# A change to a kernel

A Trainium2 kernel in raw Bass. Each change is traced through the code before it is run; then its result is given, and at the end why.

## The inputs

From the reference program:

~~~python
D_MODEL = 1024
BATCH = 1
SEQ = 1024
DEPTH = 1
DEC_BATCH = 8
DEC_SEQ = 1
PAST_LEN = 1024
PAGE_SIZE = 128
CHUNK = 128
A_GROUPS = 8
A_GROUP_DIM = 64
A_WIDTH = A_GROUPS * A_GROUP_DIM
HEAD_DIM = 64
HEADS_PER_GROUP = 4
DILATION_GROUPS = ((128, 1), (512, 4), (2048, 16))
N_DGROUPS = len(DILATION_GROUPS)
B_QK_WIDTH = N_DGROUPS * HEADS_PER_GROUP * HEAD_DIM
B_OUT_WIDTH = HEADS_PER_GROUP * HEAD_DIM
ROPE_THETA = 10000.0
IN_SPLITS = (A_WIDTH, 2 * A_WIDTH, 2 * A_WIDTH + B_QK_WIDTH, 2 * A_WIDTH + 2 * B_QK_WIDTH,
             2 * A_WIDTH + 3 * B_QK_WIDTH, 2 * A_WIDTH + 3 * B_QK_WIDTH + D_MODEL)
IN_WIDTH = 2 * A_WIDTH + 3 * B_QK_WIDTH + 2 * D_MODEL
N_EXPERT_GROUPS = 4
EXPERTS_PER_GROUP = 8
N_EXPERTS = N_EXPERT_GROUPS * EXPERTS_PER_GROUP
TOP_K = 2
D_EXPERT = 512
MOE_BLOCK = 128
EPS = 1e-6
kernel_name = 'gated_gmlp_dilated_swa_hiermoe_step'
~~~

The reference program's inputs, by name, type and shape:

~~~text
x_prompt: float32 [1, 1024, 1024]
x_sample: float32 [8, 1, 1024]
cache_kv_g0: float32 [1, 8, 128, 2, 4, 64]
cache_kv_g1: float32 [1, 8, 512, 2, 4, 64]
cache_kv_g2: float32 [1, 8, 1024, 2, 4, 64]
norm1_g: float32 [1, 1024]
w_in: float32 [1, 1024, 5376]
b_in: float32 [1, 5376]
a_ln_g: float32 [1, 512]
a_ln_b: float32 [1, 512]
w_spatial: float32 [1, 8, 128, 128]
b_spatial: float32 [1, 8, 128]
w_a_proj: float32 [1, 512, 1024]
w_b_proj: float32 [1, 256, 1024]
w_o: float32 [1, 1024, 1024]
norm2_g: float32 [1, 1024]
w_group_router: float32 [1, 1024, 4]
b_group_router: float32 [1, 4]
w_expert_router: float32 [1, 1024, 32]
b_expert_router: float32 [1, 32]
w_gate: float32 [1, 32, 1024, 512]
w_up: float32 [1, 32, 1024, 512]
w_down: float32 [1, 32, 512, 1024]
final_norm_g: float32 [1024]
~~~

## The kernel

This version passes the check below. Parts that the changes do not touch are left out, as marked.

~~~python
from contextlib import ExitStack, contextmanager
import numpy as np
import concourse.bass as bass
from concourse import mybir
from concourse.alu_op_type import AluOpType as ALU
ACT = mybir.ActivationFunctionType
F32 = mybir.dt.float32
F32R = mybir.dt.float32r
I32 = mybir.dt.int32
X = mybir.AxisListType.X
P = 128
D = 1024
KD = D // P
SEQ = 1024
NS = 8
TOK = SEQ + NS
NT = SEQ // P
TILES = NT + 1
PAST = 1024
AW = 512
NG = 3
# ... lines 22 to 25 left out
H = 4
DH = 64
HW = H * DH
# ... lines 29 to 31 left out
NE = 32
# ... lines 33 to 39 left out
CW = 256
# ... lines 41 to 44 left out
ZW = COL_GB + D
CHUNKS = []
for _g in range(NG):
    CHUNKS += [("v", _g, COL_V + _g * HW), ("q", _g, COL_Q + _g * HW), ("k", _g, COL_K + _g * HW)]
    if _g < 2:
        CHUNKS.append(("va", _g, COL_VA + _g * CW))
CHUNKS += [("u", i, COL_U + i * CW) for i in range(2)]
NC1 = len(CHUNKS)
for _i in range(4):
    CHUNKS += [("ga", _i, COL_GA + _i * CW), ("gb", _i, COL_GB + _i * CW)]
NCH = len(CHUNKS)
TC = 344
NTC = TOK // TC
STEPS = []
# ... lines 59 to 67 stand in the diff
ATT = [(g, j) for g in range(NG) for j in range(NT)]
ATT_AT = [FIRST_STEP[4 * g + 3] + 1 + j for g, j in ATT]
AT_STEP = {s: a for a, s in enumerate(ATT_AT)}
def rows(t):
    return P if t < NT else NS
def has_prev(g, j):
# ... lines 74 to 88 stand in the diff
    if g == 1:
        return ap.rearrange("(f p r) c -> p r f c", p=P, r=4)
    return ap.rearrange("(p r) c -> p r c", r=NT)
# ... lines 92 to 96 left out
    return ap.rearrange("(i r) c -> r i c", r=NT)[t]
def keeps(g, t):
    return t < NT and t * P >= SEQ - KEEP[g]
# ... lines 100 to 105 stand in the diff
        front = []
        def sem(name):
            front.append(nc.alloc_semaphore(name))
            return front[-1]
        def sem_b(name):
            return ctx.enter_context(nc.semaphore(name))
        def scratch(name, shape, dt=F32):
            return nc.dram_tensor(name, shape, dt, kind="Internal").ap()
        att_d = scratch("att_records", (NG, TOK, AR))
        v_d = scratch("v_rows", (NG, SEQ, HW))
        new_d = scratch("sample_qkv", (NG * 3, NS, HW))
# ... lines 117 to 123 left out
        class Region:
            def __init__(self, at, end=top):
                self.at, self.end = at, end
            def __call__(self, name, shape, dt=F32):
                size = int(np.prod(shape[1:])) * 4
                t = nc.alloc_sbuf_tensor_at(name, shape, dt, offset=self.at)
                self.at += (size + 31) // 32 * 32
                assert self.at <= self.end, (name, self.at, self.end)
                return t
        keep = Region(base)
        ident = keep("ident", [P, P])
# ... lines 135 to 138 left out
        bcol = keep("bias_columns", [P, ZW // P])
# ... lines 140 to 145 left out
        hh = r0("h_T_hi", [P, KD, TOK], F32R)
        hl = r0("h_T_lo", [P, KD, TOK], F32R)
# ... lines 148 to 153 left out
        def bank(i):
            return psum[:, i, :]
        def chain_of(eng, s):
            n = [0]
            def link(ins):
                n[0] += 1
                ins.then_inc(s, 1)
                eng.wait_ge(s, n[0])
            return link
# ... lines 163 to 167 left out
        kv_p = [out[2 + g].rearrange("l b s two h e -> (l b s) two (h e)") for g in range(NG)]
        kv_s = [out[5 + g].rearrange("l b s two h e -> (l b s) two (h e)") for g in range(NG)]
        v_chunk = out[8].rearrange("l b s c -> (l b s) c")
        r1 = Region(r1_at)
        va = r1("va", [P, TILES, AW])
# ... lines 173 to 193 stand in the diff
        rx = Region(r1_at, u_at)
        junk = rx("square_junk", [P, D])
        brows = rx("bias_rows", [ZW // P, P])
# ... lines 197 to 200 left out
        s_bcol = sem("bias_columns_ready")
# ... lines 202 to 209 left out
        s_b = [sem(f"bias_chunk_in{i}") for i in range(2)]
        s_cs = sem("cos_sin_in")
        s_wh = sem("w_hi_ready")
        s_wl = sem("w_lo_ready")
# ... lines 214 to 223 stand in the diff
        s_ln = sem("va_moments_ready")
        s_sc = sem("scores_ready")
        s_sb = sem("scores_masked")
# ... lines 227 to 230 left out
        s_pTb = sem("prob_T_half1")
        s_pv = sem("values_weighted")
        s_rec = sem("record_ready")
# ... lines 234 to 263 stand in the diff
            return n // 4 + 1
        with nc.Block() as block:
            @block.sync
            def _(sp):
# ... lines 268 to 270 left out
                    sp.dma_start(xin[0:rows(t), t % 3, :], x_rows[t]).then_inc(s_x[t % 3], 16)
                def load_chunk(c):
                    kind, _, col = CHUNKS[c]
# ... lines 274 to 282 stand in the diff
                sp.dma_start(g1row[:], a["norm1_g"][0].partition_broadcast(P)).then_inc(s_const, 16)
                sp.dma_start(ident[:], a["c_ident"]).then_inc(s_const, 16)
                sp.dma_start(brows[:], a["b_in"][0].rearrange("(j p) -> j p", p=P)).then_inc(s_const, 16)
                load_x(1)
# ... lines 287 to 321 stand in the diff
                    if g:
                        sp.wait_ge(s_pv, NT * g)
                    dst = vg[:].rearrange("p (r f) c -> p r f c", f=2) if g == 1 else vg[:]
                    sp.dma_start(dst, gather_rows(v_d[g], g)).then_inc(s_vg, 16)
                def store_record(n):
                    g, j = ATT[n]
                    sp.wait_ge(s_rec, n + 1)
                    sp.dma_start(perm_rows(att_d[g, 0:SEQ], g, j), rec[:, n % 4, :]) \
                      .then_inc(s_recd[n % 4], 16)
                for i in range(NSTEP + 3):
                    if i + 3 < TILES:
                        load_x(i + 3)
                    c = STEPS[i][0] if i < NSTEP else None
                    if i < NSTEP and i == FIRST_STEP[c]:
                        if 1 <= c and c + 1 <= NC1:
                            load_chunk(c + 1)
# ... lines 338 to 380 stand in the diff
                    r = rows(t)
                    act.wait_ge(s_hT, t + 1)
                    for half in range(2):
                        src = bank(3 + 2 * (t % 2) + half).rearrange("p (k q) -> p k q", k=4)[:, :, 0:r]
                        nc.scalar.copy(hh[:, 4 * half:4 * half + 4, t * P:t * P + r], src).then_inc(s_hh, 1)
                def norm_root(t):
# ... lines 387 to 393 left out
                    nc.scalar.activation(ss[0:r, t:t + 1], ss[0:r, t:t + 1], ACT.Sqrt, scale=1.0 / D,
                                         bias=eps[0:r, :]).then_inc(s_sq, 1)
# ... lines 396 to 400 left out
                nc.scalar.copy(bcol[:], bank(0)[:, 0:ZW // P]).then_inc(s_bcol, 1)
                def split_hi(c):
                    act.wait_ge(s_w[c % 2], 16 * (c // 2 + 1))
                    if c >= 2:
                        act.wait_ge(s_pj, FIRST_STEP[c - 1])
# ... lines 406 to 413 left out
                for i in range(NSTEP + 3):
# ... lines 415 to 418 left out
                    if i < NSTEP and i == SPLIT_AT[STEPS[i][0]]:
                        split_hi(STEPS[i][0] + 1)
                    if i < NSTEP and CHUNKS[STEPS[i][0]][0] == "u":
# ... lines 422 to 440 stand in the diff
                        nc.scalar.copy(probT[:, 0:H, :].rearrange("p a q -> p (a q)"), bank(5)).then_inc(s_pTa, 1)
                    if i in AT_STEP:
# ... lines 443 to 446 left out
                        for h in range(H):
                            e = nc.scalar.activation(prob[:, h, k0:2 * P], prob[:, h, k0:2 * P], ACT.Exp,
                                                     bias=rec[:, b % 4, HW + h:HW + h + 1],
                                                     accum_out=rec[:, b % 4, HW + H + h:HW + H + h + 1])
                        e.then_inc(s_ex, 1)
                    if i >= 1 and i - 1 < NSTEP and CHUNKS[STEPS[i - 1][0]][0] == "va":
                        c, t, _ = STEPS[i - 1]
                        half = va[0:rows(t), t, CHUNKS[c][1] * CW:(CHUNKS[c][1] + 1) * CW]
                        act.wait_ge(s_z, DPOS[i - 1] + 1)
                        nc.scalar.activation(half, half, ACT.Gelu_apprx_tanh).then_inc(s_gelu, 1)
            @block.vector
            def _(dve):
# ... lines 459 to 477 left out
                def norm_rows(t):
# ... lines 479 to 484 left out
                    nc.vector.scalar_tensor_tensor(xr, xr, rs, g1row[0:r, :], ALU.mult, ALU.mult).then_inc(s_hn, 1)
# ... lines 486 to 492 left out
                for i in range(NSTEP + 3):
                    if i + 3 < TILES:
                        norm_rows(i + 3)
                    if i < NSTEP and i == SPLIT_AT[STEPS[i][0]]:
                        split_lo(STEPS[i][0] + 1)
                    if i in DPOS:
                        c, t, _ = STEPS[i]
# ... lines 500 to 528 stand in the diff
                        nc.vector.tensor_copy(rec[:, b % 4, 0:HW], bank(7)[:, 0:HW]).then_inc(s_rec, 1)
                    if i >= 1 and i - 1 in AT_STEP:
                        b = AT_STEP[i - 1]
# ... lines 532 to 535 left out
                    if i in AT_STEP:
# ... lines 537 to 547 left out
                        for pair in range(2):
                            src = bank(3 + pair).rearrange("p (h k) -> p h k", h=2)[:, :, k0:2 * P]
                            nc.vector.scalar_tensor_tensor(
                                prob[:, pair:H:2, k0:2 * P], src, SCALE,
                                m.to_broadcast([P, 2, 2 * P - k0]), ALU.mult, ALU.add).then_inc(s_sb, 1)
# ... lines 553 to 564 left out
            def _(pe):
                pe.wait_ge(s_const, 16 * 3)
                nc.tensor.transpose(bank(0)[:, 0:ZW // P], brows[:], ident[0:ZW // P, 0:ZW // P]).then_inc(s_bT, 1)
                def norm_T(t):
# ... lines 569 to 572 left out
                    for k in range(KD):
                        dst = bank(3 + 2 * (t % 2) + k // 4)[:, (k % 4) * P:(k % 4) * P + r]
# ... lines 575 to 583 left out
                def project(i):
                    c, t, j = STEPS[i]
                    kind, g, _ = CHUNKS[c]
                    if i < TILES:
                        pe.wait_ge(s_hl, 2 * (i + 1))
                    if i == 0:
                        pe.wait_ge(s_bcol, 1)
                    if i == FIRST_STEP[c]:
# ... lines 592 to 594 left out
                    for k in range(KD):
                        H_, L_ = wh[:, c % 2, k], wl[:, c % 2, k]
                        if kind == "u":
                            dst = bank(i % 2)[:, 0:TC]
# ... lines 599 to 604 stand in the diff
                            trio = ((xs[0], H_), (xs[0], L_), (xs[1], H_))
                        for n, (st, mv) in enumerate(trio):
                            m = nc.tensor.matmul(dst, st, mv, start=(k == 0 and n == 0),
                                                 stop=(k == KD - 1 and n == 2))
                    m.then_inc(s_pj, 1)
                for i in range(NSTEP + 3):
                    if i < NSTEP:
# ... lines 612 to 625 stand in the diff
                        g, j = ATT[b]
                        pe.wait_ge(s_pTa, b + 1)
                        if j == 0:
# ... lines 629 to 641 left out
                    if i >= 1 and i - 1 in AT_STEP:
# ... lines 643 to 649 left out
                        for h in range(H):
                            m = nc.tensor.transpose(bank(5)[:, h * P:(h + 1) * P], prob[:, h, P:2 * P], ident[:])
                            if has_prev(g, j):
                                m = nc.tensor.transpose(bank(6)[:, h * P:(h + 1) * P], prob[:, h, 0:P], ident[:])
                        m.then_inc(s_pT, 1)
                    if i in AT_STEP:
# ... lines 656 to 662 stand in the diff
                            hp = slice(DH * (h % 2), DH * (h % 2) + DH)
                            keys = kT[hp, h // 2, j * P - P + k0:(j + 1) * P]
                            m = nc.tensor.matmul(bank(3 + h % 2)[:, (h // 2) * 2 * P + k0:(h // 2 + 1) * 2 * P],
                                                 qT[hp, h // 2, j * P:(j + 1) * P], keys, start=True, stop=True)
                        m.then_inc(s_sc, 1)
        kc = Region(r1b_at)("cached_kv", [P, NS, 2 * HW])
        e_at = r1b_at + 4 * TOK * 4
        sal = nc.alloc_sbuf_tensor_at("s_a_T_lo", [P, 4, TOK], F32R, offset=u_at)
# ... lines 671 to 810 left out
        def gate_logits(act, steps):
            for s in steps:
# ... lines 813 to 816 left out
                nc.scalar.copy(glo[:, f % 2, j * TC:(j + 1) * TC], gate_bank(s)).then_inc(s_gl, 1)
# ... lines 818 to 826 left out
        def unit_hi(act, u):
# ... lines 828 to 830 left out
            nc.scalar.copy(abh[:, u % 2, 0:proj_k(u)], abr[:, 0:proj_k(u)]).then_inc(s_abh, 1)
# ... lines 832 to 839 left out
        with nc.Block() as block:
            @block.sync
            def _(sp):
                sp.dma_start(wsp[:], a["w_spatial"][0].rearrange("g t s -> t g s")).then_inc(s_mc, 16)
                sp.dma_start(causal[:], a["c_causal_T"]).then_inc(s_mc, 16)
                sp.dma_start(lng[:], a["a_ln_g"][0].partition_broadcast(P)).then_inc(s_mc, 16)
                sp.dma_start(lnb[:], a["a_ln_b"][0].partition_broadcast(P)).then_inc(s_mc, 16)
                bs = a["b_spatial"][0].rearrange("(m two) t -> two m t", two=2)
                for two in range(2):
                    sp.dma_start(bsb[64 * two:64 * two + 64], bs[two].partition_broadcast(64)).then_inc(s_mc, 16)
                with nc.allow_non_contiguous_dma(reason="eight single elements each"):
                    sp.dma_start(w00[:], a["w_spatial"][0, :, 0, 0:1].rearrange("g o -> o g")[0]
                                 .partition_broadcast(NS)).then_inc(s_mc, 16)
                    sp.dma_start(b00[:], a["b_spatial"][0, :, 0:1].rearrange("g o -> o g")[0]
                                 .partition_broadcast(NS)).then_inc(s_mc, 16)
                caches = [a[f"cache_kv_g{g}"][0].rearrange("b (s d) two h e -> s b d (two h e)", d=d)[:, :, 0, :]
                          for g, d in enumerate(DIL)]
                def load_group(g):
# ... lines 858 to 860 left out
                    sp.dma_start(qb[:].rearrange("p b c -> p (b c)"),
                                 new_d[3 * g].rearrange("b c -> (b c)").partition_broadcast(P)).then_inc(s_qb, 16)
# ... lines 863 to 866 left out
                def load_wo(c):
                    if c >= 2:
                        sp.wait_ge(s_wol, c - 1)
                    sp.dma_start(raw[:, c % 2], wo_v[:, :, c * CW:(c + 1) * CW]).then_inc(s_wo[c % 2], 16)
# ... lines 871 to 874 left out
                sp.dma_start(v_chunk, va[0:NS, NT, :]).then_inc(s_vno, 16)
                load_gate_chunk(sp, 4)
                sp.wait_ge(s_vno, 16)
                for g in range(NG):
# ... lines 879 to 881 left out
                    for h in range(H):
                        sp.dma_start(att_d[g, SEQ:TOK, h * DH:(h + 1) * DH],
                                     us[h:h + 1, :, h * DH:(h + 1) * DH]).then_inc(s_uso, 16)
# ... lines 885 to 889 left out
                sp.wait_ge(s_uso, 16 * 6 * NG)
# ... lines 891 to 907 left out
            @block.gpsimd
            def _(pool):
                pool.wait_ge(s_mc, 16 * 8)
                for t in range(TILES):
# ... lines 912 to 918 stand in the diff
                        pool.wait_ge(s_oc, t - 1)
                    pool.dma_start(cmb[:, t % 2], att_d[:, t * P:(t + 1) * P, :].rearrange("g t c -> t g c")) \
                        .then_inc(s_cm[t % 2], 16)
                pool.wait_ge(s_sa, TILES)
                for t in range(NT):
                    load_records(t)
                    if t == 4:
                        pool.wait_ge(s_ss, NG)
                        pool.dma_start(new[:], new_d.rearrange("n b c -> b n c")).then_inc(s_new, 16)
                pool.wait_ge(s_uso, 16 * 6 * NG)
                for n in range(2):
                    pool.dma_start(st6[:, n, 0:NG, :], stat_d[:, n].rearrange("g (b h) -> b g h", h=H)) \
                        .then_inc(s_scu, 16)
                pool.wait_ge(s_oc, NT - 1)
                pool.dma_start(cmb[0:NS, 0, :, 0:HW], att_d[:, SEQ:TOK, 0:HW].rearrange("g b c -> b g c")) \
                    .then_inc(s_scu, 16)
            @block.scalar
            def _(act):
                nc.scalar.activation(mv[:, 0:NT, 1], mv[:, 0:NT, 1], ACT.Sqrt, bias=eps[:]).then_inc(s_sd, 1)
                nc.scalar.activation(mv[0:NS, NT, 1:2], mv[0:NS, NT, 1:2], ACT.Sqrt,
                                     bias=eps[0:NS, :]).then_inc(s_sd, 1)
# ... lines 940 to 982 left out
                for half in range(2):
                    nc.scalar.copy(sah[:, 2 * half:2 * half + 2, :], uT[:, 2 * half:2 * half + 2, :]).then_inc(s_sah, 1)
                    gate_logits(act, LAST[1 + half:2 + half])
                gate_logits(act, LAST[3:])
                def wo_hi(c):
                    act.wait_ge(s_wo[c % 2], 16 * (c // 2 + 1))
                    nc.scalar.copy(woh[:, c], raw[:, c % 2]).then_inc(s_woh, 1)
                for s, (u, n, j) in enumerate(GS):
# ... lines 991 to 997 left out
                    nc.scalar.activation(x_, x_, ACT.Sigmoid, bias=bcol[:, f:f + 1]).then_inc(s_sg, 1)
            @block.vector
            def _(dve):
# ... lines 1001 to 1005 left out
                for t in range(TILES):
                    r = rows(t)
                    nc.vector.tensor_scalar(va[0:r, t, :], va[0:r, t, :], mv[0:r, t, 0:1], mv[0:r, t, 1:2],
                                            ALU.subtract, ALU.mult).then_inc(s_nv, 1)
                split_lo_chunk(dve, 1)
                dve.wait_ge(s_mc, 16 * 8)
                for half in range(2):
                    dve.wait_ge(s_wsT, half + 1)
                    nc.vector.tensor_tensor(wsT[:, 4 * half:4 * half + 4, :],
                                            bank(6 + half).rearrange("p (g t) -> p g t", g=4),
                                            causal[:].unsqueeze(1).to_broadcast([P, 4, P]),
                                            ALU.mult).then_inc(s_wsm, 1)
# ... lines 1018 to 1063 left out
                def combine(t):
# ... lines 1065 to 1104 left out
                    else:
                        link(red)
                        vs = new[:].rearrange("p (g w) c -> p g w c", g=NG)
                        for g in range(NG):
# ... lines 1109 to 1111 left out
                            add = nc.vector.tensor_tensor(ocm[0:NS, :], ocm[0:NS, :], vs[:, g, 2, :], ALU.add)
# ... lines 1113 to 1145 left out
                for s, (u, n, j) in enumerate(GS):
# ... lines 1147 to 1150 left out
                    dst = mrg[:, 2 * (u // 2) + n, j * TC:(j + 1) * TC]
# ... lines 1152 to 1164 left out
            def _(pe):
# ... lines 1166 to 1173 left out
                for t in range(NT):
# ... lines 1175 to 1177 left out
                    for g in range(8):
                        dst = bank(t % 2)[64 * (g % 2):64 * (g % 2) + 64, (g // 2) * P:(g // 2 + 1) * P]
# ... lines 1180 to 1436 left out
        with nc.Block() as block:
            @block.sync
            def _(sp):
# ... lines 1440 to 1504 left out
            def _(pool):
                for buf in (1, 0):
                    pool.wait_ge(s_wop, TILES - buf)
                    pool.memset(xg[:, buf], 0.0).then_inc(s_xz, 1)
                pool.wait_ge(s_xz, 2)
                for i in range(2):
                    pool.wait_ge(s_h2o[i], 16 * len(range(i, TILES, 2)))
                pool.wait_ge(s_tb, 1)
                count = pool.alloc_register("awaited_count")
                def gather(b, buf):
                    if later(b, 2):
                        pool.wait_ge(s_xT, b - 1)
                    if later(b, 1):
                        pool.wait_ge(s_xg, 16 * b)
                    if later(b, 2):
                        nc.gpsimd.tensor_copy(idx[:], tab[:, bass.ds(b, 1)]).then_inc(s_ix, 1)
                        pool.reg_mov(count, b - 1)
                        pool.wait_ge(s_ix, 1)
                        pool.wait_ge(s_ix, count)
                    pool.indirect_dma_start(xg[:, buf], None, h2_d[:, :],
                                            bass.IndirectOffsetOnAxis(ap=idx[:] if later(b, 2) else tab[:, b:b + 1],
                                                                      axis=0),
                                            bounds_check=TOK - 1, oob_is_err=False).then_inc(s_xg, 16)
                def scatter(b):
                    if later(b, 1):
                        pool.wait_ge(s_yo, 16 * b)
                    nc.gpsimd.tensor_copy(odx[:], tab[:, bass.ds(b + NBMAX, 1)]).then_inc(s_ox, 1)
                    pool.reg_mov(count, b + 1)
                    pool.wait_ge(s_ox, 1)
                    pool.wait_ge(s_ox, count)
                    pool.reg_mov(count, 2 * b + 2)
                    pool.wait_ge(s_ox, 1)
                    pool.wait_ge(s_y, count)
                    pool.indirect_dma_start(ys_d[:, :], bass.IndirectOffsetOnAxis(ap=odx[:], axis=0),
                                            yb[:], None, bounds_check=2 * TOK - 1,
                                            oob_is_err=False).then_inc(s_yo, 16)
                def body(b, even, odd):
                    gather(b + 1, 1 - odd)
                    if later(b, 2):
                        scatter(b - 2)
                gather(0, 0)
                last2 = over_blocks(pool, body)
                scatter(last2)
                scatter(last2 + 1)
                pool.wait_ge(s_xg, 16 * last2 + 48)
                pool.wait_ge(s_yo, 16 * last2 + 32)
            @block.scalar
            def _(act):
# ... lines 1553 to 1557 left out
                def root(t):
# ... lines 1559 to 1563 left out
                    nc.scalar.activation(ss[0:r, t:t + 1], ss[0:r, t:t + 1], ACT.Sqrt, scale=1.0 / D,
                                         bias=eps[0:r, :]).then_inc(s_sq5, 1)
# ... lines 1566 to 1645 left out
                for i, t in enumerate(ORDER):
# ... lines 1647 to 1656 left out
                    nc.scalar.activation(ss[0:r, t:t + 1], ss[0:r, t:t + 1], ACT.Sqrt, scale=1.0 / D,
                                         bias=eps[0:r, :]).then_inc(s_sq8, 1)
            @block.vector
            def _(dve):
# ... lines 1661 to 1883 left out
            def _(pe):
# ... lines 1885 to 1915 left out
                def ranks(t):
                    dst = rank_bank(t)[:, 0:NE]
# ... lines 1918 to 1998 left out
                def down(b, halves=range(2), last=False):
# ... lines 2000 to 2005 left out
                    for u in halves:
# ... lines 2007 to 2010 left out
                        at = u if last else 4 + u
# ... lines 2012 to 2037 left out
                for n, t in enumerate(BY_PE):
# ... lines 2039 to 2042 left out
                    for half in range(2):
                        cols = slice(512 * half, 512 * half + 512)
                        dst = bank(2 * (n % 2) + half)
# ... lines 2046 to 2095 left out
~~~

## The check

Each version is built for the chip and then run in the instruction-level simulator with its race detector on. The run must end, and the outputs must be finite and agree with the reference within bounds. A version can fail by a data race, a semaphore race, a deadlock, NaN or inf, wrong values, a read of memory that it has not written, or a refusal by the build. The simulator fills memory that was never written with NaN and refuses most reads of bytes that still belong to an earlier tile.

## Change 1, to the kernel above

~~~diff
--- before.py
+++ after.py
@@ -59,9 +59,12 @@
 for _c in range(NC1):
     if CHUNKS[_c][0] == "u":
         STEPS += [(_c, n, j) for n in range(2) for j in range(NTC)]
+    elif CHUNKS[_c][0] in "qk":
+        STEPS += [(_c, n, j) for j in range(3) for n in range(2)]
     else:
         STEPS += [(_c, t, 0) for t in range(TILES)]
 NSTEP = len(STEPS)
+TJ = ((0, 352), (352, 704), (704, TOK))
 FIRST_STEP = [min(i for i, s in enumerate(STEPS) if s[0] == c) for c in range(NC1)]
 FIRST_STEP.append(NSTEP)
 SPLIT_AT = [FIRST_STEP[c] + (6 if c == 0 else 1) for c in range(NC1)]
@@ -74,15 +77,6 @@
     return (g == 0 and j > 0) or (g == 1 and j % 2 == 1)
 def token_cols(t):
     return slice(t * P, t * P + rows(t))
-def place_cols(ap, g, t):
-    if g == 0:
-        return ap[:, :, t * P:(t + 1) * P]
-    n = 4 if g == 1 else NT
-    return ap.rearrange("p a (r i) -> p a r i", r=n)[:, :, :, t * P // n:(t + 1) * P // n]
-def by_residue(ap, g):
-    if g == 0:
-        return ap
-    return ap.rearrange("p a (i r) -> p a r i", r=4 if g == 1 else NT)
 def gather_rows(ap, g):
     if g == 0:
         return ap.rearrange("(j p) c -> p j c", p=P)
@@ -100,6 +94,17 @@
 def kept_rows(ap, g, t):
     first = t * P - (SEQ - KEEP[g])
     return ap[first:first + P]
+KEPT_COLS = [[7], [2 * n + 1 for n in range(4)], list(range(NT))]
+TURNS = []
+for _g in range(NG):
+    TURNS += [(FIRST_STEP[4 * _g + 3] + 1 + _n, _g, _t) for _n, _t in enumerate([None] + KEPT_COLS[_g])]
+TURN_AT = {at: n for n, (at, _, _) in enumerate(TURNS)}
+KEPT_POS = {n: m for m, n in enumerate(n for n, (_, _, t) in enumerate(TURNS) if t is not None)}
+COS_AT = 7
+def turned_rows(ap, g, n):
+    if g == 0:
+        return ap
+    return ap.rearrange("(i r) c -> r i c", r=4 if g == 1 else NT)[KEPT_COLS[g].index(n)]
 def build(nc, a, out):
     ctx = ExitStack()
     with ctx:
@@ -173,21 +178,24 @@
         u_at = r1.at
         uT = r1("u_T", [P, 4, TOK])
         r1b_at = r1.at
-        qT = r1("q_T", [P, 2, SEQ])
-        kT = r1("k_T", [P, 2, SEQ])
+        qT = r1("q_T", [P, 2, TOK])
+        kT = r1("k_T", [P, 2, TOK])
         vg = r1("v_group", [P, NT, HW])
         vn = r1("v_natural", [P, 4, HW])
-        cs = r1("cos_sin", [P, TILES, 2 * DH])
         brow = r1("bias_row", [P, 2, CW])
+        cs = Region(r1.at, r1.at + 12288)("cos_sin", [P, TILES, 2, 2 * DH])
+        cosT, sinT = uT[:, 2], uT[:, 3]
         prob = r1("prob", [P, H, 2 * P])
         probT = r1("prob_T", [P, 2 * H, P])
         rec = r1("record", [P, 4, AR])
         mask = r1("mask_band", [P, 2 * P])
         mask2 = r1("mask_residues", [P, P])
         lnst = r1("ln_stats", [P, 16])
-        zr = r1("z_rows", [P, 2, HW])
-        rot = r1("rotated", [P, 3, HW])
-        ropet = r1("rope_term", [P, 2, HW])
+        zf = r1("z_features", [P, 3, 352])
+        zs = r1("z_halves_swapped", [P, 3, 352])
+        rot = r1("kept_key_rows", [P, 3, HW])
+        qks = r1("sample_q_k", [NS, 2, HW])
+        vsm = r1("sample_v", [NS, HW])
         rx = Region(u_at, r1b_at)
         xin = rx("x_in", [P, 3, D])
         g1row = rx("norm1_row", [P, D])
@@ -214,10 +222,16 @@
         s_pj = sem("projected")
         s_z = sem("z_rows_ready")
         s_fm = sem("feature_rows_ready")
-        s_rope = sem("rotated_ready")
-        s_rT = sem("rotated_transposed")
+        s_rp = sem("rotation_terms")
+        s_zs = [sem(f"halves_swapped{i}") for i in range(3)]
+        s_csT = sem("cos_sin_transposed")
+        s_cst = sem("cos_sin_T_ready")
+        s_rT = sem("keys_turned_back")
+        s_kr = sem("key_rows_ready")
+        s_qs = sem("sample_q_k_stored")
+        s_vs = sem("sample_v_stored")
         s_qk = sem("qk_T_ready")
-        s_ro = [sem(f"rotated_stored{i}") for i in range(3)]
+        s_ro = [sem(f"key_rows_stored{i}") for i in range(3)]
         s_vo = [sem(f"v_rows_stored{i}") for i in range(4)]
         s_vg = sem("v_group_in")
         s_gelu = sem("va_gelu_done")
@@ -234,30 +248,23 @@
         s_recd = [sem(f"record_stored{i}") for i in range(4)]
         s_dve = sem("vector_chain")
         s_pool = sem("pool_chain")
-        RING = [i for i, (c, t, _) in enumerate(STEPS)
-                if CHUNKS[c][0] in "qk" or (CHUNKS[c][0] == "v" and t == NT)]
-        RPOS = {s: n for n, s in enumerate(RING)}
-        def stores(i):
-            c, t, _ = STEPS[i]
-            kind, g, _ = CHUNKS[c]
-            if t == NT:
-                return 1 if kind == "q" else 2
-            return 1 if kind == "k" and keeps(g, t) else 0
-        def ring_stored(n):
-            return sum(stores(RING[m]) for m in range(n % 3, n + 1, 3))
         def v_stored(n):
             return sum(1 + keeps(m // NT, m % NT) for m in range(n % 4, n + 1, 4))
-        TRANSPOSED = [i for i in RING if STEPS[i][1] < NT and CHUNKS[STEPS[i][0]][0] in "qk"]
-        TPOS = {s: n for n, s in enumerate(TRANSPOSED)}
-        ROTATED = [i for i in RING if CHUNKS[STEPS[i][0]][0] in "qk"]
-        ROTPOS = {s: n for n, s in enumerate(ROTATED)}
-        EVICT_DVE = [i for i, s in enumerate(STEPS) if CHUNKS[s[0]][0] != "u"]
+        QK = [i for i, s in enumerate(STEPS) if CHUNKS[s[0]][0] in "qk"]
+        QPOS = {s: n for n, s in enumerate(QK)}
+        ADDED = [0]
+        for i in QK:
+            ADDED.append(ADDED[-1] + (2 if STEPS[i][2] == 2 else 1))
+        EVICT_DVE = [i for i, s in enumerate(STEPS) if CHUNKS[s[0]][0][0] == "v"]
         DPOS = {s: n for n, s in enumerate(EVICT_DVE)}
+        FPOS = {s: n for n, s in enumerate(i for i in range(NSTEP) if i not in DPOS)}
+        def bias_loads(c):
+            return sum(CHUNKS[n][0][0] == "v" for n in range(c % 2, c + 1, 2))
         def wait_evicted(eng, i):
             if i in DPOS:
                 eng.wait_ge(s_z, DPOS[i] + 1)
             else:
-                eng.wait_ge(s_fm, i - len(EVICT_DVE) + 1)
+                eng.wait_ge(s_fm, FPOS[i] + 1)
         def with_prev(n):
             return sum(has_prev(*ATT[m]) for m in range(n))
         def rec_stored(n):
@@ -274,9 +281,10 @@
                     if c >= 2:
                         sp.wait_ge(s_wl, c - 1)
                     sp.dma_start(raw[:, c % 2], w_in_v[:, :, col:col + CW]).then_inc(s_w[c % 2], 16)
-                    if c < NC1 and kind != "u":
-                        if c >= 2:
-                            sp.wait_ge(s_z, DPOS[FIRST_STEP[c - 1] - 1] + 1)
+                    if c < NC1 and kind[0] == "v":
+                        if bias_loads(c) > 1:
+                            old = max(n for n in range(c % 2, c, 2) if CHUNKS[n][0][0] == "v")
+                            sp.wait_ge(s_z, DPOS[FIRST_STEP[old + 1] - 1] + 1)
                         sp.dma_start(brow[:, c % 2, :], a["b_in"][0, col:col + CW].partition_broadcast(P)) \
                           .then_inc(s_b[c % 2], 16)
                 load_x(0)
@@ -287,35 +295,38 @@
                 sp.dma_start(raw[:, 0], w_in_v[:, :, CHUNKS[0][2]:CHUNKS[0][2] + CW]).then_inc(s_w[0], 16)
                 load_x(2)
                 sp.dma_start(raw[:, 1], w_in_v[:, :, CHUNKS[1][2]:CHUNKS[1][2] + CW]).then_inc(s_w[1], 16)
-                for c in range(2):
-                    sp.dma_start(brow[:, c], a["b_in"][0, CHUNKS[c][2]:CHUNKS[c][2] + CW].partition_broadcast(P)) \
-                      .then_inc(s_b[c], 16)
-                sp.dma_start(cs[:], a["c_rope"][0].rearrange("t p c -> p t c")).then_inc(s_cs, 16)
+                sp.dma_start(brow[:, 0], a["b_in"][0, CHUNKS[0][2]:CHUNKS[0][2] + CW].partition_broadcast(P)) \
+                  .then_inc(s_b[0], 16)
+                for w in range(2):
+                    for half in range(2):
+                        sp.dma_start(cs[:, :, w, DH * half:DH * half + DH],
+                                     a["c_rope"][0].rearrange("t p c -> p t c")[:, :, DH * w:DH * w + DH]) \
+                          .then_inc(s_cs, 16)
                 sp.dma_start(mask[:], a["c_mask"]).then_inc(s_mask, 16)
                 sp.dma_start(mask2[:], a["c_mask2"]).then_inc(s_mask, 16)
                 def store_rows(i):
                     c, t, _ = STEPS[i]
                     kind, g, _ = CHUNKS[c]
-                    if kind in "qk":
-                        if stores(i):
-                            sp.wait_ge(s_rope, ROTPOS[i] + 1)
-                    elif t == NT:
+                    if kind == "v":
                         sp.wait_ge(s_z, DPOS[i] + 1)
-                    if i in RPOS:
-                        s = RPOS[i] % 3
-                        which = "qkv".index(kind)
                         if t == NT:
-                            sp.dma_start(new_d[3 * g + which], rot[0:NS, s, :]).then_inc(s_ro[s], 16)
-                            if kind != "q":
-                                sp.dma_start(kv_s[g][:, which - 1], rot[0:NS, s, :]).then_inc(s_ro[s], 16)
-                        elif kind == "k" and keeps(g, t):
-                            sp.dma_start(kept_rows(kv_p[g][:, 0], g, t), rot[:, s, :]) \
-                              .then_inc(s_ro[s], 16)
-                    elif kind == "v":
-                        sp.wait_ge(s_z, DPOS[i] + 1)
-                        sp.dma_start(v_d[g, t * P:(t + 1) * P], vn[:, t % 4, :]).then_inc(s_vo[t % 4], 16)
-                        if keeps(g, t):
-                            sp.dma_start(kept_rows(kv_p[g][:, 1], g, t), vn[:, t % 4, :]).then_inc(s_vo[t % 4], 16)
+                            sp.dma_start(new_d[3 * g + 2], vsm[:]).then_inc(s_vs, 16)
+                            sp.dma_start(kv_s[g][:, 1], vsm[:]).then_inc(s_vs, 16)
+                        else:
+                            sp.dma_start(v_d[g, t * P:(t + 1) * P], vn[:, t % 4, :]).then_inc(s_vo[t % 4], 16)
+                            if keeps(g, t):
+                                sp.dma_start(kept_rows(kv_p[g][:, 1], g, t), vn[:, t % 4, :]) \
+                                    .then_inc(s_vo[t % 4], 16)
+                def store_turned(n):
+                    _, g, t = TURNS[n]
+                    sp.wait_ge(s_kr, n + 1)
+                    if t is None:
+                        for which in range(2):
+                            sp.dma_start(new_d[3 * g + which], qks[:, which, :]).then_inc(s_qs, 16)
+                        sp.dma_start(kv_s[g][:, 0], qks[:, 1, :]).then_inc(s_qs, 16)
+                    else:
+                        m = KEPT_POS[n]
+                        sp.dma_start(turned_rows(kv_p[g][:, 0], g, t), rot[:, m % 3, :]).then_inc(s_ro[m % 3], 16)
                 def load_values(g):
                     for t in range(NT - 4, NT):
                         sp.wait_ge(s_vo[t % 4], 16 * v_stored(NT * g + t))
@@ -338,43 +349,19 @@
                     if 2 <= i < NSTEP + 2:
                         store_rows(i - 2)
                         c2, t2, _ = STEPS[i - 2]
-                        if CHUNKS[c2][0] == "k" and t2 == 0:
+                        if CHUNKS[c2][0] == "k" and i - 2 == FIRST_STEP[c2]:
                             load_values(CHUNKS[c2][1])
+                    if i - 2 in TURN_AT:
+                        store_turned(TURN_AT[i - 2])
                     if i - 4 in AT_STEP:
                         store_record(AT_STEP[i - 4])
                 load_chunk(NC1 + 1)
                 for s in range(3):
-                    sp.wait_ge(s_ro[s], 16 * ring_stored(max(n for n in range(len(RING)) if n % 3 == s)))
+                    sp.wait_ge(s_ro[s], 16 * len(range(s, len(KEPT_POS), 3)))
+                sp.wait_ge(s_qs, 48 * NG)
+                sp.wait_ge(s_vs, 32 * NG)
                 for s in range(4):
                     sp.wait_ge(s_recd[s], 16 * rec_stored(max(n for n in range(len(ATT)) if n % 4 == s)))
-            @block.gpsimd
-            def _(pool):
-                link = chain_of(pool, s_pool)
-                for i in ROTATED:
-                    c, t, _ = STEPS[i]
-                    g, r, n = CHUNKS[c][1], rows(STEPS[i][1]), ROTPOS[i]
-                    slot = RPOS[i] % 3
-                    pool.wait_ge(s_z, DPOS[i] + 1)
-                    pool.wait_ge(s_cs, 16)
-                    z = zr[0:r, n % 2, :].rearrange("p (h e) -> p h e", h=H)
-                    cosb = cs[0:r, t, 0:DH].unsqueeze(1).to_broadcast([r, H, DH])
-                    sin_lo = cs[0:r, t, DH:DH + 32].unsqueeze(1).to_broadcast([r, H, 32])
-                    sin_hi = cs[0:r, t, DH + 32:2 * DH].unsqueeze(1).to_broadcast([r, H, 32])
-                    t0 = ropet[0:r, 0, :].rearrange("p (h e) -> p h e", h=H)
-                    t1 = ropet[0:r, 1, :].rearrange("p (h e) -> p h e", h=H)
-                    pool.tensor_tensor(t0, z, cosb, ALU.mult).then_inc(s_pool, 1)
-                    pool.tensor_tensor(t1[:, :, 0:32], z[:, :, 32:DH], sin_lo, ALU.mult).then_inc(s_pool, 1)
-                    pool.tensor_tensor(t1[:, :, 32:DH], z[:, :, 0:32], sin_hi, ALU.mult).then_inc(s_pool, 1)
-                    pool.wait_ge(s_pool, 3 * (n + 1))
-                    if RPOS[i] >= 3:
-                        old = RING[RPOS[i] - 3]
-                        if old in TPOS:
-                            pool.wait_ge(s_rT, TPOS[old] + 1)
-                        if ring_stored(RPOS[old]):
-                            pool.wait_ge(s_ro[slot], 16 * ring_stored(RPOS[old]))
-                    pool.tensor_tensor(rot[0:r, slot, :], ropet[0:r, 0, :], ropet[0:r, 1, :], ALU.add) \
-                        .then_inc(s_rope, 1)
-                    pool.wait_ge(s_rope, n + 1)
             @block.scalar
             def _(act):
                 def h_hi(t):
@@ -422,19 +409,45 @@
                         c, n, j = STEPS[i]
                         f = 2 * CHUNKS[c][1] + n
                         act.wait_ge(s_pj, i + 1)
-                        act.wait_ge(s_bcol, 1)
+                        act.wait_ge(s_qk, ADDED[-1] if f >= 2 else ADDED[-3])
                         nc.scalar.activation(uT[:, f, j * TC:(j + 1) * TC], bank(i % 2)[:, 0:TC],
                                              ACT.Gelu_apprx_tanh,
                                              bias=bcol[:, COL_U // P + f:COL_U // P + f + 1]).then_inc(s_fm, 1)
-                    if i >= 2 and i - 2 in TPOS:
-                        n = TPOS[i - 2]
-                        c, t, _ = STEPS[i - 2]
-                        dst = qT if CHUNKS[c][0] == "q" else kT
+                    if i in QPOS:
+                        c, n, j = STEPS[i]
+                        m = QPOS[i]
+                        w = TJ[j][1] - TJ[j][0]
+                        f = CHUNKS[c][2] // P + n
+                        act.wait_ge(s_pj, i + 1)
+                        if m == 0:
+                            act.wait_ge(s_bcol, 1)
+                        if m >= 3:
+                            act.wait_ge(s_qk, ADDED[m - 2])
+                        nc.scalar.activation(zf[:, m % 3, 0:w], bank(i % 2)[:, 0:w], ACT.Identity,
+                                             bias=bcol[:, f:f + 1]).then_inc(s_fm, 1)
+                        act.wait_ge(s_fm, FPOS[i] + 1)
+                        for q in range(4):
+                            to, of = slice(32 * q, 32 * q + 32), slice(32 * (q ^ 1), 32 * (q ^ 1) + 32)
+                            nc.scalar.dma_start(zs[to, m % 3, 0:w], zf[of, m % 3, 0:w]).then_inc(s_zs[m % 3], 16)
+                    if 0 <= i - 1 - COS_AT < 5:
+                        f = i - 1 - COS_AT
+                        w = min(2 * P, TOK - 2 * P * f)
+                        act.wait_ge(s_csT, f + 1)
+                        nc.scalar.copy(cosT[:, 2 * P * f:2 * P * f + w], bank(2)[:, 0:w]).then_inc(s_cst, 1)
+                        nc.scalar.copy(sinT[:, 2 * P * f:2 * P * f + w], bank(2)[:, 2 * P:2 * P + w]).then_inc(s_cst, 1)
+                    if i - 1 in TURN_AT:
+                        n = TURN_AT[i - 1]
+                        _, g, t = TURNS[n]
                         act.wait_ge(s_rT, n + 1)
-                        g = CHUNKS[c][1]
-                        nc.scalar.copy(place_cols(dst[:], g, t),
-                                       by_residue(bank(2)[:, 0:2 * P].rearrange("p (a q) -> p a q", a=2), g)) \
-                            .then_inc(s_qk, 1)
+                        if t is None:
+                            if g:
+                                act.wait_ge(s_qs, 48 * g)
+                            nc.scalar.copy(qks[:].rearrange("p w c -> p (w c)"), bank(2)[0:NS, :]).then_inc(s_kr, 1)
+                        else:
+                            m = KEPT_POS[n]
+                            if m >= 3:
+                                act.wait_ge(s_ro[m % 3], 16 * (m // 3))
+                            nc.scalar.copy(rot[:, m % 3, :], bank(2)[:, 0:HW]).then_inc(s_kr, 1)
                     if i >= 1 and i - 1 in AT_STEP:
                         b = AT_STEP[i - 1]
                         act.wait_ge(s_pT, b + 1)
@@ -500,29 +513,47 @@
                         kind, g, _ = CHUNKS[c]
                         r = rows(t)
                         dve.wait_ge(s_pj, i + 1)
-                        dve.wait_ge(s_b[c % 2], 16 * (c // 2 + 1))
-                        if kind in "qk":
-                            if ROTPOS[i] >= 2:
-                                dve.wait_ge(s_rope, ROTPOS[i] - 1)
-                            dst = zr[0:r, ROTPOS[i] % 2, :]
-                        elif kind == "va":
+                        dve.wait_ge(s_b[c % 2], 16 * bias_loads(c))
+                        if kind == "va":
                             dst = va[0:r, t, g * CW:(g + 1) * CW]
                         elif t < NT:
                             if NT * g + t >= 4:
                                 dve.wait_ge(s_vo[t % 4], 16 * v_stored(NT * g + t - 4))
                             dst = vn[:, t % 4, :]
                         else:
-                            if RPOS[i] >= 3:
-                                old = RING[RPOS[i] - 3]
-                                if old in TPOS:
-                                    dve.wait_ge(s_rT, TPOS[old] + 1)
-                                if ring_stored(RPOS[old]):
-                                    dve.wait_ge(s_ro[RPOS[i] % 3], 16 * ring_stored(RPOS[old]))
-                            dst = rot[0:r, RPOS[i] % 3, :]
+                            if g:
+                                dve.wait_ge(s_vs, 32 * g)
+                            dst = vsm[:]
                         nc.vector.tensor_tensor(dst, bank(i % 2)[0:r, 0:CW], brow[0:r, c % 2, :],
                                                 ALU.add).then_inc(s_z, 1)
                     if i + 2 < TILES:
                         h_lo(i + 2)
+                    if i - 2 in QPOS:
+                        c, n, j = STEPS[i - 2]
+                        kind, g, _ = CHUNKS[c]
+                        m = QPOS[i - 2]
+                        t0, t1 = TJ[j]
+                        z, y = zf[:, m % 3, 0:t1 - t0], zs[:, m % 3, 0:t1 - t0]
+                        to = (qT if kind == "q" else kT)[:, n, :]
+                        if m == 0:
+                            dve.wait_ge(s_cst, 10)
+                        dve.wait_ge(s_fm, FPOS[i - 2] + 1)
+                        dve.wait_ge(s_zs[m % 3], 64 * (m // 3 + 1))
+                        nc.vector.tensor_tensor(z, z, cosT[:, t0:t1], ALU.mult).then_inc(s_rp, 1)
+                        nc.vector.tensor_tensor(y, y, sinT[:, t0:t1], ALU.mult).then_inc(s_rp, 1)
+                        dve.wait_ge(s_rp, 2 * m + 2)
+                        wp = min(t1, SEQ) - t0
+                        if g == 0:
+                            parts = (to[:, t0:t0 + wp], z[:, 0:wp], y[:, 0:wp])
+                        else:
+                            nr = 4 if g == 1 else NT
+                            parts = (to[:, 0:SEQ].rearrange("p (r i) -> p r i", r=nr)[:, :, t0 // nr:(t0 + wp) // nr],
+                                     z[:, 0:wp].rearrange("p (i r) -> p r i", r=nr),
+                                     y[:, 0:wp].rearrange("p (i r) -> p r i", r=nr))
+                        nc.vector.tensor_tensor(*parts, ALU.add).then_inc(s_qk, 1)
+                        if j == 2:
+                            nc.vector.tensor_tensor(to[:, SEQ:TOK], z[:, wp:wp + NS], y[:, wp:wp + NS],
+                                                    ALU.add).then_inc(s_qk, 1)
                     if i >= 2 and i - 2 in AT_STEP:
                         b = AT_STEP[i - 2]
                         dve.wait_ge(s_pv, b + 1)
@@ -599,6 +630,12 @@
                             xs = (hh[:, k, j * TC:(j + 1) * TC], hl[:, k, j * TC:(j + 1) * TC])
                             H_, L_ = H_[:, t * P:(t + 1) * P], L_[:, t * P:(t + 1) * P]
                             trio = ((H_, xs[0]), (H_, xs[1]), (L_, xs[0]))
+                        elif kind in "qk":
+                            t0, t1 = TJ[j]
+                            dst = bank(i % 2)[:, 0:t1 - t0]
+                            xs = (hh[:, k, t0:t1], hl[:, k, t0:t1])
+                            H_, L_ = H_[:, t * P:(t + 1) * P], L_[:, t * P:(t + 1) * P]
+                            trio = ((H_, xs[0]), (H_, xs[1]), (L_, xs[0]))
                         else:
                             dst = bank(i % 2)[0:rows(t), 0:CW]
                             xs = (hh[:, k, token_cols(t)], hl[:, k, token_cols(t)])
@@ -612,14 +649,31 @@
                         project(i)
                     if i + 2 < TILES:
                         norm_T(i + 2)
-                    if i >= 2 and i - 2 in TPOS:
-                        n = TPOS[i - 2]
-                        pe.wait_ge(s_rope, ROTPOS[i - 2] + 1)
+                    if 0 <= i - COS_AT < 5:
+                        f = i - COS_AT
+                        pe.wait_ge(s_cs, 64)
+                        if f:
+                            pe.wait_ge(s_cst, 2 * f)
+                        for t in range(2 * f, min(2 * f + 2, TILES)):
+                            rt = rows(t)
+                            for w in range(2):
+                                at = 2 * P * w + P * (t - 2 * f)
+                                m = nc.tensor.transpose(bank(2)[:, at:at + rt], cs[0:rt, t, w, :], ident[0:rt, 0:rt])
+                        m.then_inc(s_csT, 1)
+                    if i in TURN_AT:
+                        n = TURN_AT[i]
+                        _, g, t = TURNS[n]
+                        pe.wait_ge(s_qk, 16 * (g + 1))
                         if n:
-                            pe.wait_ge(s_qk, n)
+                            pe.wait_ge(s_kr, n)
                         for pair in range(2):
-                            m = nc.tensor.transpose(bank(2)[:, pair * P:(pair + 1) * P],
-                                                    rot[:, RPOS[i - 2] % 3, pair * P:(pair + 1) * P], ident[:])
+                            if t is None:
+                                for w, of in enumerate((qT, kT)):
+                                    m = nc.tensor.transpose(bank(2)[0:NS, HW * w + P * pair:HW * w + P * pair + P],
+                                                            of[:, pair, SEQ:TOK], ident[:])
+                            else:
+                                m = nc.tensor.transpose(bank(2)[:, pair * P:(pair + 1) * P],
+                                                        kT[:, pair, t * P:(t + 1) * P], ident[:])
                         m.then_inc(s_rT, 1)
                     if i >= 2 and i - 2 in AT_STEP:
                         b = AT_STEP[i - 2]
@@ -656,7 +710,7 @@
                         b = AT_STEP[i]
                         g, j = ATT[b]
                         k0 = 0 if has_prev(g, j) else P
-                        pe.wait_ge(s_qk, 2 * NT * (g + 1))
+                        pe.wait_ge(s_qk, 16 * (g + 1))
                         if b:
                             pe.wait_ge(s_sb, 2 * b)
                         for h in range(H):
@@ -912,7 +966,7 @@
                     r = rows(t)
                     pool.wait_ge(s_nv, t + 1)
                     pool.tensor_tensor(va[0:r, t, :], va[0:r, t, :], lng[0:r, :], ALU.mult).then_inc(s_pool, 1)
-                    pool.wait_ge(s_pool, 3 * len(ROTATED) + t + 1)
+                    pool.wait_ge(s_pool, t + 1)
                     pool.tensor_tensor(va[0:r, t, :], va[0:r, t, :], lnb[0:r, :], ALU.add).then_inc(s_vn, 1)
                 def load_records(t):
                     if t >= 2:
~~~

### Trace

1. The diff, hunk by hunk.
- STEPS: q and k chunks get 6 steps `(c, n, j)`; `TJ` is new.
- `place_cols` and `by_residue` go. `KEPT_COLS`, `TURNS`, `TURN_AT`, `KEPT_POS`, `COS_AT = 7` and `turned_rows` come.
- SBUF: `qT`/`kT` widen to TOK. `cs` overlays `prob` onward, and `cosT`/`sinT` overlay `uT[:, 2]`, `uT[:, 3]`. `zf`, `zs`, `qks`, `vsm` are new; `zr`, `ropet` go.
- Semaphores: `s_rp`, `s_zs`, `s_csT`, `s_cst`, `s_kr`, `s_qs`, `s_vs` come; `s_rope` goes. Counting tables: `QPOS`, `ADDED`, `FPOS`, `bias_loads`.
- sync: bias loads for v kinds only, four `cs` DMAs, new stores, new final waits.
- gpsimd: the rotation block is removed.
- scalar: u waits on `s_qk`; q/k eviction plus four swap DMAs; cos/sin copies from bank 2; turned copies from bank 2.
- vector: v kinds only in the eviction; rotation into `qT`/`kT`.
- PE: feature-major q/k projection, cos/sin transposes into bank 2, turned transposes into bank 2, the threshold on `s_qk` now written `16 * (g + 1)`.
- Second block: the `s_pool` threshold becomes `t + 1`.

2. Step numbers. CHUNKS is v0 q0 k0 va0 v1 q1 k1 va1 v2 q2 k2 u0 u1. A v or va chunk has TILES = 9 steps, the others 6. FIRST_STEP is 0, 9, 15, 21, 30, 39, 45, 51, 60, 69, 75, 81, 87, and NSTEP = 93. Steps 9, 10, 11, 12 are therefore QPOS 0, 1, 2, 3. TURNS fall at 22-23, 52-56 and 82-90. `in "qk"` is false for "v" and "va", so only q and k take the new branch.

3. `s_qk` totals. Each chunk adds 1,1,1,1,2,2 = 8, so a group adds 16 and `ADDED[-1]` = 48. `pe.wait_ge(s_qk, 16 * (g + 1))` matches. For g = 0 the last k step is 20. The vector engine adds it at i = 22, after a wait for `s_pj` 23. PE issues `project(22)` before its turn at i = 22, so that pair closes.

4. Bias rows. `bias_loads` gives 1 for c = 0 and 3, 2 for c = 4 and 7, 3 for c = 8. Slot 1 is first loaded for c = 3, and `dve.wait_ge(s_b[c % 2], 16 * bias_loads(c))` asks 16. For c = 4 the reload waits for `s_z` 9, the last use of chunk 0. No fault here.

5. Overlays: does `cosT` land on live `xin`? `xin` takes bytes 0 to 12288 of the u area and `g1row` 12288 to 16384; `cosT` takes 8256 to 12384 and `sinT` the rest. The last reader of `xin` is `norm_T(8)` on PE at i = 6. The first cos transpose is PE i = 7, and the scalar copy waits for `s_csT`. The Trainium skill's TensorE page says matmuls complete in program order, which carries the order. `norm_T` consumes rows that the vector engine had normalised, so `g1row` is dead as well. `cs` takes 9216 bytes, inside 12288; `prob` is first written at i = 22, behind the chain through `s_cst`. The overlay is sound.

6. Space. Growth is 128 + 8448 + 2048 + 1024 − 4608 − 4096 = 2944 bytes. `top`, `base` and part of the keep region are left out, so the total cannot be formed.

7. The cos/sin pipeline. PE at i = 7..11 transposes f = 0..4, each behind `pe.wait_ge(s_cst, 2 * f)`. The scalar engine copies under `if 0 <= i - 1 - COS_AT < 5`, so at i = 8..12. Each f adds 2 to `s_cst`: i = 8 gives 2, i = 9 gives 4, i = 10 gives 6, i = 11 gives 8, i = 12 gives 10. For f = 4 only tile 8 is handled, with w = 8.

8. Who needs `s_cst` 10? The vector engine, at `i - 2 in QPOS` with m = 0, thus i = 11: `if m == 0: dve.wait_ge(s_cst, 10)`. The first `.then_inc(s_qk, 1)` comes after this wait. Can the scalar engine reach its copies of i = 12 without `s_qk`?

9. The scalar stream from i = 9. Step 9 is m = 0: it waits for `s_pj` 10 and `s_bcol`, evicts, issues four DMAs, then copies f = 1. Step 10 is m = 1, then f = 2. Step 11 is m = 2, then f = 3, leaving `s_cst` = 8. At i = 12, QPOS m = 3 comes first in program text: `if m >= 3: act.wait_ge(s_qk, ADDED[m - 2])`, with ADDED[1] = 1. Only after that block stand the copies for f = 4.

10. The cycle: scalar i = 12 waits for `s_qk` >= 1. `s_qk` is raised only by the vector rotation, whose first instance sits at i = 11 behind `s_cst` >= 10. `s_cst` stands at 8, and its last two increments follow the scalar wait in the same stream. Could another increment help? The removed scalar copy was the old source of `s_qk`; the other printed uses of both semaphores are waits. Each engine's block is one instruction stream with its own program counter, so the scalar engine cannot pass its wait. The cycle holds on every schedule.

11. Could something fail before i = 12? Bank 2 alternates between PE and the scalar engine by `s_csT`/`s_cst`, so it has no collision. The swap DMAs of m = 0..2 write distinct `zs` slots after `act.wait_ge(s_fm, FPOS[i] + 1)`. Each slot's semaphore gets 64 per use, and a slot is reused only after its add, so no wait there is ambiguous. The transposes take `cs[0:rt, t, w, :]`, 128 wide, after `s_cs` 64, into 128 partitions by rt columns. The swap DMAs start at multiples of 32 and leave from the scalar queue, and no rule of the DMA page is broken.

12. Remaining places, briefly. Residue splits divide evenly: 352/16 = 22, 704/16 = 44, and 320/16 = 20 for the last part. `s_kr` counts one per turn in order on both sides. `qks` reuse waits for 48·g and `vsm` for 32·g. The second block's `s_pool` count of `t + 1` agrees with the removed gpsimd increments.

13. Weighing. The cycle of step 10 is certain and is met at loop trips 11 and 12 of the first block, before any attention work. The only rival is the unseen space total, which shows no printed fault. The forecast is that the scalar and vector engines block on each other for ever.

Verdict before the run: it deadlocks (chance of passing: 3 in 100).

### Result

The version deadlocked.

~~~text
DeadlockException: Deadlock detected!
simulate(): machine quiescent with 41 timeline(s) still parked — deadlock:
  core 0 I-1161: parked on SemWait { wait: SyncWait { sync_type: semaphore, id: 129, ant_name: Some("cos_sin_T_ready"), wait_mode: sem_ge_imm, wait_value: Some(10), wait_reg: None }, receive_overhead_ns: 11 }
  core 0 I-152: parked on SemWait { wait: SyncWait { sync_type: semaphore, id: 131, ant_name: Some("key_rows_ready"), wait_mode: sem_ge_imm, wait_value: Some(1), wait_reg: None }, receive_overhead_ns: 0 }
  core 0 I-2303: parked on SemWait { wait: SyncWait { sync_type: semaphore, id: 123, ant_name: Some("feature_rows_ready"), wait_mode: sem_ge_imm, wait_value: Some(4), wait_reg: None }, receive_overhead_ns: 29 }
~~~

## Trying a fix

Step 10 found it: `cos_sin_T_ready` 10 is the vector wait under `m == 0`; `feature_rows_ready` 4 is PE's wait for step 12; `key_rows_ready` 1 is sync's `store_turned(0)`. The last cos/sin copies must precede the `s_qk` wait, so their block moves ahead.

~~~diff
--- before.py
+++ after.py
@@ -414,4 +414,10 @@
                                              ACT.Gelu_apprx_tanh,
                                              bias=bcol[:, COL_U // P + f:COL_U // P + f + 1]).then_inc(s_fm, 1)
+                    if 0 <= i - 1 - COS_AT < 5:
+                        f = i - 1 - COS_AT
+                        w = min(2 * P, TOK - 2 * P * f)
+                        act.wait_ge(s_csT, f + 1)
+                        nc.scalar.copy(cosT[:, 2 * P * f:2 * P * f + w], bank(2)[:, 0:w]).then_inc(s_cst, 1)
+                        nc.scalar.copy(sinT[:, 2 * P * f:2 * P * f + w], bank(2)[:, 2 * P:2 * P + w]).then_inc(s_cst, 1)
                     if i in QPOS:
                         c, n, j = STEPS[i]
@@ -430,10 +436,4 @@
                             to, of = slice(32 * q, 32 * q + 32), slice(32 * (q ^ 1), 32 * (q ^ 1) + 32)
                             nc.scalar.dma_start(zs[to, m % 3, 0:w], zf[of, m % 3, 0:w]).then_inc(s_zs[m % 3], 16)
-                    if 0 <= i - 1 - COS_AT < 5:
-                        f = i - 1 - COS_AT
-                        w = min(2 * P, TOK - 2 * P * f)
-                        act.wait_ge(s_csT, f + 1)
-                        nc.scalar.copy(cosT[:, 2 * P * f:2 * P * f + w], bank(2)[:, 0:w]).then_inc(s_cst, 1)
-                        nc.scalar.copy(sinT[:, 2 * P * f:2 * P * f + w], bank(2)[:, 2 * P:2 * P + w]).then_inc(s_cst, 1)
                     if i - 1 in TURN_AT:
                         n = TURN_AT[i - 1]
~~~

At i = 12 the scalar engine now waits only for `s_csT` 5 before its last two copies. PE supplies it at i = 11, needing `s_cst` 8 from scalar i = 11 and the eviction of step 9. The vector engine then gets 10 and raises `s_qk` for m = 3. Counts, space and bank 2 order are unchanged. The remaining risk is a later fault that the deadlock hid, in the turned stores or a left-out line. Chance of passing: 80 in 100.

The patched version passed the check.

The run confirms that the deadlock is gone, in the simulator; the patched version was not run on a chip. The move cures the fault and drops no part of the change; the f = 1 to 4 copies now precede their trip's eviction and swap DMAs. "must precede" is too strong: m = 0 reads columns 0 to 352, so a vector wait for `s_cst` 4, raised by part, would do. Which PE line waits for step 12 is left out.

## Why change 1 failed

A wait placed before an increment in one stream holds that increment back. The Trainium skill's overview gives each engine its own instruction stream, so the scalar engine cannot pass its own wait. Before the change the rotation waited for `s_cs`, which a DMA from the sync queue raised, and no scalar copy fed the table. A chip would hang too (not run).

The trace in hindsight. The forecast was right. Steps 8 to 10 decided it, and they hold. The step numbers, the `s_qk` total of 16 per group, the bias counts and the 2944 bytes recount as written. Step 12 divides by 16, but the code takes `nr = 4 if g == 1 else NT` and NT is 8: the figures are 352/8 = 44, 704/8 = 88 and 320/8 = 40, which are still whole. Step 5 rested partly on left-out lines of `norm_T`, and step 6 left the space total open. The patched version, with the same buffers and the same `COS_AT`, settles for the check that the space fits and that the overlay of `cosT` on `xin` holds.

To carry over. When a change spreads a table's preparation over loop trips of one engine, list that engine's waits that come before the last increment. Check that none depends on work that a consumer does only after its wait for the whole table.
